# Convolution and pooling mixer plus gated MLP block with RMS norms

A Trainium2 kernel in Tile, and a series of changes to it. Each change is traced through the code, then its result is given.

The weights stream in as 364 units of [128, 1024]; each unit is loaded into a "raw" slot and split by ScalarE and VectorE into an F32R high part and low part, and TensorE forms three products per block in PSUM. `begin(u)` opens a unit: it keeps splits four units ahead through `ahead`, advances `clock`, calls due `late` functions, evacuates finished PSUM pairs from `waiting`, and spends `credit` on the first-in, first-out list `background`, which holds the 31-tap convolutions and the layer norm. During the mixer phase `pinned` keeps the compute engines in program order; tracked tile dependencies and slot releases order the engines against each other. `finish_background` empties both lists before `w_out` reads the layer-norm rows, and `gate` functions then feed `w_down`. The residual in `xT` is transposed in place by 32×32 blocks, so the last stage adds it in row layout and stores the output.

## The reference

~~~python
import jax, jax.numpy as jnp
from jax import lax
import numpy as np
D_MODEL = 2048
BATCH = 1
SEQ = 256
DEPTH = 1
CHUNK = 64
HEAD_DIM = 128
D_MIX = D_MODEL
W_A = 6 * HEAD_DIM
W_B = 6 * HEAD_DIM
N_POOL_GROUPS = 4
POOL_WINDOWS = (2, 4, 8, 16)
G_C = HEAD_DIM
W_C = N_POOL_GROUPS * G_C
D_IN_TOT = 3 * W_A + 2 * W_B + W_C
K_SHORT = 3
K_CONFORMER = 31
K_FFN = 3
D_FF = 5632
RMS_EPS = 1e-6
LN_EPS = 1e-5
kernel_name = "hybrid_conv_pool_streaming_trunk"
def rms_norm(x, g):
    xf = x.astype(jnp.float32)
    y = xf * lax.rsqrt(jnp.mean(xf * xf, axis=-1, keepdims=True) + RMS_EPS)
    return (y * g.astype(jnp.float32)).astype(x.dtype)
def layer_norm(x, g, b):
    xf = x.astype(jnp.float32)
    mu = jnp.mean(xf, axis=-1, keepdims=True)
    var = jnp.mean(jnp.square(xf - mu), axis=-1, keepdims=True)
    y = (xf - mu) * lax.rsqrt(var + LN_EPS)
    return (y * g.astype(jnp.float32) + b.astype(jnp.float32)).astype(x.dtype)
def causal_depthwise_conv(x, w):
    k, c = w.shape
    return lax.conv_general_dilated(
        x, w[:, None, :].astype(x.dtype),
        window_strides=(1,), padding=[(k - 1, 0)],
        dimension_numbers=("NWC", "WIO", "NWC"),
        feature_group_count=c)
def trailing_mean_minus_self(x, window):
    s = x.shape[1]
    xf = x.astype(jnp.float32)
    c = jnp.cumsum(xf, axis=1)
    c_shift = jnp.pad(c, ((0, 0), (window, 0), (0, 0)))[:, :s]
    counts = jnp.minimum(jnp.arange(1, s + 1, dtype=jnp.float32), float(window))[None, :, None]
    return ((c - c_shift) / counts - xf).astype(x.dtype)
def short_gated_conv_mixer(u_a, conv_w):
    b_gate, c_gate, v = jnp.split(u_a, 3, axis=-1)
    return b_gate * causal_depthwise_conv(c_gate * v, conv_w)
def conformer_conv_mixer(u_b, conv_w, conv_b, ln_g, ln_b):
    val, gate = jnp.split(u_b, 2, axis=-1)
    glu = val * jax.nn.sigmoid(gate)
    y = causal_depthwise_conv(glu, conv_w) + conv_b
    y = layer_norm(y, ln_g, ln_b)
    return jax.nn.silu(y)
def multiscale_pool_mixer(u_c, pool_w, pool_scale):
    bsz, s, _ = u_c.shape
    groups = u_c.reshape(bsz, s, N_POOL_GROUPS, G_C)
    pooled = jnp.stack(
        [trailing_mean_minus_self(groups[:, :, gi], w) for gi, w in enumerate(POOL_WINDOWS)],
        axis=2)
    mixed = jnp.einsum("bsgc,gcd->bsgd", pooled, pool_w)
    return mixed.reshape(bsz, s, W_C) * pool_scale
def conv_gated_mlp(h, w_up, conv_w, conv_b, w_down):
    up = h @ w_up
    up = causal_depthwise_conv(up, conv_w) + conv_b
    gate, val = jnp.split(up, 2, axis=-1)
    return (jax.nn.silu(gate) * val) @ w_down
def setup_inputs(seed: int = 0) -> dict:
    key = jax.random.key(seed)
    ks = jax.random.split(key, 20)
    f32 = jnp.float32
    nrm = lambda k, shape, scale: jax.random.normal(k, shape, f32) * scale
    gain = lambda k, shape: 1.0 + 0.05 * jax.random.normal(k, shape, f32)
    return {
        "x": jax.random.normal(ks[0], (BATCH, SEQ, D_MODEL), f32),
        "norm_mix_pre": gain(ks[1], (DEPTH, D_MODEL)),
        "norm_mix_post": gain(ks[2], (DEPTH, D_MODEL)),
        "norm_ffn_pre": gain(ks[3], (DEPTH, D_MODEL)),
        "norm_ffn_post": gain(ks[4], (DEPTH, D_MODEL)),
        "w_in": nrm(ks[5], (DEPTH, D_MODEL, D_IN_TOT), D_MODEL ** -0.5),
        "conv_a_w": nrm(ks[6], (DEPTH, K_SHORT, W_A), K_SHORT ** -0.5),
        "conv_b_w": nrm(ks[7], (DEPTH, K_CONFORMER, W_B), K_CONFORMER ** -0.5),
        "conv_b_bias": nrm(ks[8], (DEPTH, W_B), 0.01),
        "ln_b_gain": gain(ks[9], (DEPTH, W_B)),
        "ln_b_bias": nrm(ks[10], (DEPTH, W_B), 0.01),
        "pool_w": nrm(ks[11], (DEPTH, N_POOL_GROUPS, G_C, G_C), G_C ** -0.5),
        "pool_scale": 1.0 + 0.1 * jax.random.normal(ks[12], (DEPTH, W_C), f32),
        "w_out": nrm(ks[13], (DEPTH, D_MIX, D_MODEL), D_MIX ** -0.5),
        "w_up": nrm(ks[14], (DEPTH, D_MODEL, 2 * D_FF), D_MODEL ** -0.5),
        "conv_ffn_w": nrm(ks[15], (DEPTH, K_FFN, 2 * D_FF), K_FFN ** -0.5),
        "conv_ffn_bias": nrm(ks[16], (DEPTH, 2 * D_FF), 0.01),
        "w_down": nrm(ks[17], (DEPTH, D_FF, D_MODEL), D_FF ** -0.5),
    }
def reference(x, norm_mix_pre, norm_mix_post, norm_ffn_pre, norm_ffn_post,
              w_in, conv_a_w, conv_b_w, conv_b_bias, ln_b_gain, ln_b_bias,
              pool_w, pool_scale, w_out, w_up, conv_ffn_w, conv_ffn_bias, w_down):
    for l in range(DEPTH):
        h = rms_norm(x, norm_mix_pre[l])
        u = h @ w_in[l]
        u_a = u[..., :3 * W_A]
        u_b = u[..., 3 * W_A:3 * W_A + 2 * W_B]
        u_c = u[..., 3 * W_A + 2 * W_B:]
        y_a = short_gated_conv_mixer(u_a, conv_a_w[l])
        y_b = conformer_conv_mixer(u_b, conv_b_w[l], conv_b_bias[l], ln_b_gain[l], ln_b_bias[l])
        y_c = multiscale_pool_mixer(u_c, pool_w[l], pool_scale[l])
        y = jnp.concatenate([y_a, y_b, y_c], axis=-1) @ w_out[l]
        x = x + rms_norm(y, norm_mix_post[l])
        h = rms_norm(x, norm_ffn_pre[l])
        f = conv_gated_mlp(h, w_up[l], conv_ffn_w[l], conv_ffn_bias[l], w_down[l])
        x = x + rms_norm(f, norm_ffn_post[l])
    return x
_drawn_inputs = setup_inputs
def setup_inputs(seed=0):
    import zlib
    import numpy as np
    out = dict(_drawn_inputs(seed))
    spreads = {}
    factors = {'conv_b_bias': 6.861, 'ln_b_gain': 2.693, 'ln_b_bias': 22.232, 'conv_ffn_bias': 6.916}
    for name, (base, spread) in spreads.items():
        noise = np.random.default_rng([zlib.crc32(name.encode()), seed]).standard_normal(out[name].shape)
        drawn = base * np.exp(spread * noise) if base else spread * noise
        out[name] = __import__('jax').numpy.asarray(drawn.astype(out[name].dtype))
    for name, factor in factors.items():
        out[name] = (out[name] * factor).astype(out[name].dtype)
    return out
~~~

## The kernel

This version passes the check below.

~~~python
from contextlib import ExitStack
import concourse.bass as bass
import concourse.tile as tile
from concourse import mybir
from concourse.masks import make_identity
from concourse._compat import with_exitstack
F32 = mybir.dt.float32
F32R = mybir.dt.float32r
BF16 = mybir.dt.bfloat16
AF = mybir.ActivationFunctionType
ALU = mybir.AluOpType
P = 128
T = 256
D = 2048
KD = D // P
N_HEADS = 6
N_POOL = 4
K_B = 31
KF = 44
RMS_EPS = 1e-6
LN_EPS = 1e-5
WINDOWS = (2, 4, 8, 16)
_FIELDS = [
    ("g_mix", KD), ("g_post", KD), ("g_ffn", KD), ("ca", 3 * N_HEADS), ("cb", K_B * N_HEADS),
    ("cbb", N_HEADS), ("lng", N_HEADS), ("lnb", N_HEADS), ("ps", N_POOL), ("cf", 3 * 2 * KF),
    ("cfb", 2 * KF),
]
_AT, _n = {}, 0
for _name, _w in _FIELDS:
    _AT[_name] = _n
    _n += _w
NV = _n
GROUP_IN, GROUP_OUT, GROUP_UP = 4, 8, 8
IN_PAIRS = (
    [("head", i, (18 + i, 24 + i)) for i in range(N_HEADS)]
    + [("pool", g, (30 + g, 31 + g)) for g in range(0, N_POOL, 2)]
    + [
        x
        for i in range(0, N_HEADS, 2)
        for x in (
            ("cv", i, (6 + i, 12 + i)),
            ("cv", i + 1, (7 + i, 13 + i)),
            ("b", i, (i, i + 1)),
        )
    ]
)
IN_ORDER = [m for _, _, pair in IN_PAIRS for m in pair]
OUT_ORDER = [12, 13, 14, 15] + list(range(0, 12))
UP_ORDER = [x for j in range(KF) for x in (j, KF + j)]
NATURAL = list(range(KF))
PAD = 8
AHEAD = 4
SLOT, SPLIT, TAP = 11.2, 4.9, 1.65
LOAD = {"head": 2.8, "pool": 3.2, "cv": 3.2, "b": 2.8}
@with_exitstack
def trunk_kernel(ctx: ExitStack, tc, xt, vec, g_row, pool_w, w_in, w_out, w_up, w_down, out):
    nc = tc.nc
    const = ctx.enter_context(tc.tile_pool(name="const", bufs=1))
    units = ctx.enter_context(tc.tile_pool(name="units", bufs=5))
    psum = ctx.enter_context(tc.tile_pool(name="psum", bufs=3, space=bass.MemoryType.PSUM))
    psmall = ctx.enter_context(tc.tile_pool(name="psmall", bufs=2, space=bass.MemoryType.PSUM))
    stat = ctx.enter_context(tc.tile_pool(name="stat", bufs=2))
    stream = (
        [w_in[i] for i in range(68)]
        + [w_out[i] for i in range(32)]
        + [w_up[i] for i in range(176)]
        + [w_down[i] for i in range(88)]
    )
    raws, parts = {}, {}
    pinned, loading = [True], [True]
    def pin(ins, where=pinned):
        if where[0]:
            tc.keep_in_program_order(ins)
        return ins
    class InOrder:
        def __init__(self, engine):
            self.engine = engine
        def __getattr__(self, name):
            issue = getattr(self.engine, name)
            return lambda *a, **kw: pin(issue(*a, **kw))
    tensor, vector, scalar, gpsimd = (
        InOrder(e) for e in (nc.tensor, nc.vector, nc.scalar, nc.gpsimd)
    )
    def cut(pieces):
        n = 1024 // pieces
        return [slice(c * n, (c + 1) * n) for c in range(pieces)]
    def load(i, pieces=1):
        raws[i] = units.tile([P, 1024], F32, tag="raw", bufs=4, name=f"raw{i}")
        for s in cut(pieces):
            pin(nc.sync.dma_start(raws[i][:, s], stream[i][:, s]), loading)
    def split_hi(i, pieces=1, ahead=None):
        if i not in raws:
            load(i)
        hi = units.tile([P, 1024 + PAD], F32R, tag="whi", name=f"whi{i}")[:, :1024]
        lo = units.tile([P, 1024 + PAD], F32R, tag="wlo", name=f"wlo{i}")[:, :1024]
        parts[i] = (hi, lo)
        for j, s in enumerate(cut(pieces)):
            if ahead:
                ahead(j)
            pin(nc.scalar.activation(hi[:, s], raws[i][:, s], AF.Copy))
    def split_lo(i, pieces=1, ahead=None):
        raw = raws.pop(i)
        hi, lo = parts[i]
        for j, s in enumerate(cut(pieces)):
            if ahead:
                ahead(j)
            pin(nc.vector.tensor_tensor(
                lo[:, s], raw[:, s], hi[:, s].bitcast(F32), ALU.subtract
            ))
    done = [0]
    def ahead(i, fn=None):
        todo = range(done[0], min(i + AHEAD + 1, len(stream)))
        done[0] = max(done[0], todo.stop)
        for j in todo:
            split_hi(j)
            if fn:
                fn()
                fn = None
            split_lo(j)
        if fn:
            fn()
    background, late, waiting = [], [], []
    clock, closed, credit = [0], [False], [0.0]
    def work(cost, fn):
        background.append((cost, fn))
    def later(n, fn, cost=0):
        late.append((clock[0] + n, fn, cost))
    def begin(u):
        ahead(u)
        clock[0] += 1
        credit[0] = min(credit[0], TAP) + SLOT - SPLIT
        due = [e for e in late if e[0] <= clock[0]]
        for e in due:
            late.remove(e)
            credit[0] -= e[2]
            e[1]()
        while waiting:
            evacuate = waiting.pop(0)
            credit[0] -= evacuate[0]
            evacuate[1]()
        while background and not closed[0] and credit[0] >= background[0][0]:
            cost, fn = background.pop(0)
            credit[0] -= cost
            fn()
    def finish_background():
        while background or late:
            while background and not closed[0]:
                background.pop(0)[1]()
            if late:
                late.pop(0)[1]()
    xT = const.tile([P, KD, T], F32, name="xT")
    vec_sb = const.tile([P, NV], F32, name="vec_sb")
    n_first = 3 * KD
    def load_x(k, n, engine=nc.sync):
        src = xt[k // 4][:, (k % 4) * T : (k % 4 + n) * T]
        pin(engine.dma_start(xT[:, k : k + n].rearrange("p k t -> p (k t)"), src), loading)
    load_x(0, 1)
    scalar.dma_start(vec_sb[:, :n_first], vec[:, :n_first])
    load_x(1, 1, nc.scalar)
    load_x(2, 2, nc.scalar)
    load(0, 2)
    load(1, 2)
    for c in range(2, 4):
        load_x(2 * c, 2)
        load(c)
    idle = const.tile([P, P], BF16, name="idle")
    vector.memset(idle, 0.0)
    table = const.tile([P, 1], F32, name="table")
    scalar.activation(table, idle[:, :1], AF.Copy)
    def banks(name):
        return psum.tile([P, 2, 512], F32, tag="mm", name=name)
    def keep_busy(n):
        warm = banks("warm")[:, 0]
        for _ in range(n):
            tc.keep_in_program_order(
                tensor.matmul(
                    warm, idle, idle[:, None, :].to_broadcast([P, 4, P]), start=True, stop=True
                )
            )
    keep_busy(10)
    def v(name, i):
        return vec_sb[:, _AT[name] + i : _AT[name] + i + 1]
    ones = const.tile([P, P], F32, name="ones")
    gpsimd.memset(ones, 1.0)
    ident = const.tile([P, P], F32, name="ident")
    make_identity(nc, ident)
    mhalf = const.tile([P, 2], F32, name="mhalf")
    gpsimd.memset(mhalf, -0.5)
    def rsqrt(ssq, n, count, eps, name):
        m = stat.tile([P, n], F32, tag=f"m{n}", name=f"m_{name}")
        pin(nc.vector.tensor_scalar(m, ssq, 1.0 / count, eps, ALU.mult, ALU.add))
        r = stat.tile([P, n], F32, tag=f"r{n}", name=f"r_{name}")
        gpsimd.tensor_tensor(r, m, mhalf[:, :n], ALU.pow)
        return r
    def squares_by_token(parts_, name):
        ps = psmall.tile([P, 512], F32, tag="small", name=f"ss_{name}")
        cols = [(t, o) for t in parts_ for o in range(0, t.shape[-1], T)]
        for h in range(2):
            for n, (t, o) in enumerate(cols):
                tensor.matmul(
                    ps[:, h : h + 1], t[:, o + h * P : o + (h + 1) * P], ones[:, :1],
                    start=(n == 0), stop=(n == len(cols) - 1),
                )
        return ps[:, :2]
    def token_rsqrt(parts_, count, eps, name):
        return rsqrt(squares_by_token(parts_, name), 2, count, eps, name)
    def over_partitions(r, name):
        ps = psmall.tile([P, 512], F32, tag="small", name=f"bc_{name}")
        for h in range(2):
            tensor.matmul(
                ps[:, h * P : (h + 1) * P], r[:, h : h + 1].to_broadcast([P, P]), ident,
                start=True, stop=True,
            )
        return ps[:, :T]
    def product(ps, w_hi, w_lo, h, opens, last):
        terms = ((w_hi, h[:, 0]), (w_hi, h[:, 1]), (w_lo, h[:, 0]))
        for n, (w, x) in enumerate(terms):
            tensor.matmul(
                ps, w, x, start=opens and n == 0, stop=last and n == 2, skip_group_check=True
            )
    def wide_product(ps, w_hi, w_lo, h, opens, last):
        def by_lo():
            tensor.matmul(ps[:, :T], w_lo, h[:, 0], start=False, stop=False)
        if last:
            by_lo()
        tensor.matmul(ps, w_hi, h, start=opens, stop=last)
        if not last:
            by_lo()
    def mm_column(u0, ps, ht, order=NATURAL, wide=False):
        for h in range(2):
            begin(u0 + h)
            whi, wlo = parts.pop(u0 + h)
            for kk in range(8):
                k = 8 * h + kk
                c = slice(kk * P, (kk + 1) * P)
                args = (whi[:, c], wlo[:, c], ht[:, order[k]], k == 0, k == KD - 1)
                if wide:
                    wide_product(ps, *args)
                else:
                    product(ps[:, :T], *args)
    def mm_pair(u0, name, ht, order=NATURAL, wide=False):
        ps = banks(name)
        mm_column(u0, ps[:, 0], ht, order, wide)
        mm_column(u0 + 2, ps[:, 1], ht, order, wide)
        return ps if wide else ps[:, :, :T]
    def mm_group(u0, name, ht, n, before, order=NATURAL):
        pss = []
        for m in range(n // 4):
            ps = banks(f"{name}{m}")
            pss += [ps[:, j].rearrange("p (j t) -> p j t", j=2) for j in range(2)]
        rows = 8 // n
        for u in range(KD // rows):
            for kk in range(rows):
                before(rows * u + kk)
            begin(u0 + u)
            whi, wlo = parts.pop(u0 + u)
            for kk in range(rows):
                k = rows * u + kk
                for m in range(n):
                    c = slice((kk * n + m) * P, (kk * n + m + 1) * P)
                    product(
                        pss[m // 2][:, m % 2], whi[:, c], wlo[:, c], ht[:, order[k]],
                        k == 0 and m % 2 == 0, k == KD - 1,
                    )
        return pss
    def padded(pool, name, **kw):
        t = pool.tile([P, KD, 2 * T + PAD], F32R, name=name, **kw)
        return t[:, :, : 2 * T].rearrange("p k (j t) -> p k j t", j=2)
    def twice(t):
        return t[:, None, :].to_broadcast([P, 2, T])
    with tc.tile_pool(name="mix", bufs=1) as mix, tc.tile_pool(name="mixt", bufs=2) as mixt:
        h1 = padded(const, "h1", tag="ht")
        stats = {}
        sum_x = mix.tile([P, 512], F32, tag="sum", name="sum_x")
        def square_sum(src, total, first, name):
            sq = total
            if not first:
                sq = mixt.tile([P, 512], F32, tag="sq", name=name)
            pin(nc.scalar.activation(sq, src, AF.Square))
            if not first:
                gpsimd.tensor_tensor(total, total, sq, ALU.add)
        def two(t, kg):
            return t[:, 2 * kg : 2 * kg + 2].rearrange("p k t -> p (k t)")
        def make_hi(k, ht, gain):
            pin(nc.scalar.activation(ht[:, k, 0], xT[:, k], AF.Copy, scale=v(gain, k)))
        def make_lo(k, ht, gain):
            pin(nc.vector.scalar_tensor_tensor(
                ht[:, k, 1], xT[:, k], v(gain, k), ht[:, k, 0].bitcast(F32),
                ALU.mult, ALU.subtract,
            ))
        def step(n):
            ks = (2 * n, 2 * n + 1)
            if n:
                for k in ks:
                    make_hi(k, h1, "g_mix")
                split_hi(n, 2 if n < 3 else 1)
                for k in ks:
                    make_lo(k, h1, "g_mix")
                split_lo(n, 2 if n < 3 else 1)
            else:
                split_hi(0, 2, ahead=lambda j: make_hi(j, h1, "g_mix"))
                split_lo(0, 2, ahead=lambda j: make_lo(j, h1, "g_mix"))
            if 0 < n < 5:
                load_x(2 * n + 6, 2)
            square_sum(two(xT, n), sum_x, n == 0, f"sqx{n}")
            done[0] = n + 1
        def scales_a():
            stats["rx"] = token_rsqrt([sum_x], D, RMS_EPS, "x")
        def start(k):
            if k % 2 == 0:
                for n in range(done[0], min(k // 2 + AHEAD + 1, KD // 2)):
                    step(n)
            if k == KD - 4:
                later(2, scales_a)
                later(3, lambda: token_scales())
        first = mm_group(0, "in", h1, GROUP_IN, start)
        edge = mix.tile([P, N_POOL, 16], F32, name="edge")
        for g, w in enumerate(WINDOWS):
            for t in range(w - 1):
                gpsimd.memset(edge[:, g, t : t + 1], float(w) / (t + 1))
        pin(nc.sync.dma_start(vec_sb[:, n_first:], vec[:, n_first:]), loading)
        pw_sb = mix.tile([P, N_POOL, P], F32, name="pw_sb")
        pin(nc.sync.dma_start(pw_sb, pool_w.rearrange("g c d -> c g d")), loading)
        loading[0] = False
        y_t = padded(mix, "y_t")
        yo = mix.tile([P, KD, T], F32, name="yo")
        glu6 = mix.tile([P, N_HEADS, T], F32, name="glu6")
        acc6 = mix.tile([P, N_HEADS, 2, T], F32, name="acc6")
        totals = [mix.tile([P, T], F32, name=f"lnt{j}") for j in range(2)]
        def token_scales():
            bc = over_partitions(stats["rx"], "x")
            r_bc = mix.tile([P, T], F32, name="r_bc")
            scalar.activation(r_bc, bc, AF.Copy)
            rr_bc = mix.tile([P, T], F32, name="rr_bc")
            scalar.activation(rr_bc, bc, AF.Square)
            stats["r"], stats["rr"] = r_bc, rr_bc
        def keep(k, y):
            scalar.activation(y_t[:, k, 0], y, AF.Copy)
            vector.tensor_tensor(y_t[:, k, 1], y, y_t[:, k, 0].bitcast(F32), ALU.subtract)
        def tmp(name):
            return mixt.tile([P, T], F32, tag="t", bufs=7, name=name)
        heads = {}
        def head_glu(i, ps):
            vg = mixt.tile([P, 2, T], F32, tag="vg", name=f"vg{i}")
            vector.tensor_tensor(vg, ps, twice(stats["r"]), ALU.mult)
            scalar.activation(vg[:, 1], vg[:, 1], AF.Sigmoid)
            glu = glu6[:, i]
            gpsimd.tensor_tensor(glu, vg[:, 0], vg[:, 1], ALU.mult)
            acc = [acc6[:, i, j] for j in range(2)]
            cb = lambda s: v("cb", (K_B - 1 - s) * N_HEADS + i)
            def open_():
                scalar.activation(
                    acc[0], glu, AF.Identity, scale=cb(0), bias=v("cbb", i)
                )
                scalar.activation(acc[1], glu, AF.Copy, scale=cb(1))
            def tap(s):
                a, o = acc[s % 2], s - s % 2
                vector.scalar_tensor_tensor(
                    a[:, o:], glu[:, : T - o], cb(s), a[:, o:], ALU.mult, ALU.add
                )
            def close():
                gpsimd.tensor_tensor(
                    acc[0][:, 1:], acc[0][:, 1:], acc[1][:, : T - 1], ALU.add
                )
                if i:
                    a = heads[0][0] if i == 1 else totals[0]
                    gpsimd.tensor_tensor(totals[0], a, acc[0], ALU.add)
            heads[i] = acc
            def enqueue():
                work(0, open_)
                for s in range(2, K_B):
                    work(TAP, lambda s=s: tap(s))
                work(0, close)
            later(1, enqueue)
        def layer_norm():
            acc = [heads[i][0] for i in range(N_HEADS)]
            sq = [heads[i][1] for i in range(N_HEADS)]
            tot = totals
            def mean():
                closed[0] = True
                later(3, mean_product)
            def mean_product():
                ps = psmall.tile([P, 512], F32, tag="small", name="ln_mean")
                tensor.matmul(ps[:, :T], ones, tot[0], start=True, stop=True)
                mu = mix.tile([P, T], F32, name="mu")
                scalar.activation(mu, ps[:, :T], AF.Copy, scale=1.0 / (N_HEADS * P))
                stats["mu"] = mu
                closed[0] = False
            def centre(i):
                vector.tensor_tensor(acc[i], acc[i], stats["mu"], ALU.subtract)
                scalar.activation(sq[i], acc[i], AF.Square)
                if i:
                    a = sq[0] if i == 1 else tot[1]
                    gpsimd.tensor_tensor(tot[1], a, sq[i], ALU.add)
            def variance():
                closed[0] = True
                later(3, variance_product)
            def variance_product():
                stats["rl"] = token_rsqrt([tot[1]], N_HEADS * P, LN_EPS, "ln")
                later(1, spread)
            def spread():
                stats["ln"] = over_partitions(stats["rl"], "ln")
                closed[0] = False
            def finish(i):
                vector.tensor_tensor(acc[i], acc[i], stats["ln"], ALU.mult)
                scalar.activation(
                    acc[i], acc[i], AF.Silu, scale=v("lng", i), bias=v("lnb", i)
                )
                keep(N_HEADS + i, acc[i])
            work(0, mean)
            for i in range(N_HEADS):
                work(TAP, lambda i=i: centre(i))
            work(0, variance)
            for i in range(N_HEADS):
                work(2 * TAP, lambda i=i: finish(i))
        def pool_group(g, u):
            w = WINDOWS[g]
            pad = 16
            up = mixt.tile([P, pad + T], F32, tag="up", name=f"up{g}")
            gpsimd.memset(up[:, :pad], 0.0)
            vector.tensor_tensor(up[:, pad:], u, stats["r"], ALU.mult)
            s, step, at = up, 1, 0
            while step < w:
                n = mixt.tile([P, pad + T], F32, tag="t", bufs=7, name=f"win{g}_{step}")
                at += step
                gpsimd.tensor_tensor(
                    n[:, at:], s[:, at:], s[:, at - step : pad + T - step], ALU.add
                )
                s, step = n, 2 * step
            def close():
                vector.tensor_tensor(
                    s[:, pad : pad + w - 1], s[:, pad : pad + w - 1], edge[:, g, : w - 1],
                    ALU.mult,
                )
                pooled = tmp(f"pooled{g}")
                vector.scalar_tensor_tensor(
                    pooled, s[:, pad:], 1.0 / w, up[:, pad:], ALU.mult, ALU.subtract
                )
                later(4, lambda: product(pooled), 2)
            def product(pooled):
                ps = psmall.tile([P, 512], F32, tag="small", name=f"pool{g}")
                tensor.matmul(ps[:, :T], pw_sb[:, g], pooled, start=True, stop=True)
                k = 2 * N_HEADS + g
                scalar.activation(y_t[:, k, 0], ps[:, :T], AF.Copy, scale=v("ps", g))
                vector.scalar_tensor_tensor(
                    y_t[:, k, 1], ps[:, :T], v("ps", g), y_t[:, k, 0].bitcast(F32),
                    ALU.mult, ALU.subtract,
                )
            later(3, close, 3)
        def short_conv(i, ps):
            ca = lambda k: v("ca", k * N_HEADS + i)
            cv = tmp(f"cv{i}")
            vector.tensor_tensor(cv, ps[:, 0], stats["rr"], ALU.mult)
            vector.tensor_tensor(cv, ps[:, 1], cv, ALU.mult)
            a = tmp(f"sa{i}")
            scalar.activation(a, cv, AF.Copy, scale=ca(2))
            stats[f"a{i}"] = a
            def taps():
                for s in (1, 2):
                    vector.scalar_tensor_tensor(
                        a[:, s:], cv[:, : T - s], ca(2 - s), a[:, s:], ALU.mult, ALU.add
                    )
            later(1, taps, 2 * TAP)
        def short_gate(i, ps):
            br = mixt.tile([P, 2, T], F32, tag="vg", name=f"br{i}")
            vector.tensor_tensor(br, ps, twice(stats["r"]), ALU.mult)
            for j in range(2):
                gpsimd.tensor_tensor(br[:, j], br[:, j], stats.pop(f"a{i + j}"), ALU.mult)
            later(2, lambda: [keep(i + j, br[:, j]) for j in range(2)], 2 * TAP)
        def evacuate(kind, i, ps):
            if kind == "head":
                head_glu(i, ps)
                if i == N_HEADS - 1:
                    later(1, layer_norm)
            elif kind == "pool":
                for j in range(2):
                    pool_group(i + j, ps[:, j])
            elif kind == "cv":
                short_conv(i, ps)
            else:
                short_gate(i, ps)
        def wait_for(kind, i, ps):
            waiting.append((LOAD[kind], lambda: evacuate(kind, i, ps)))
        u0 = 8
        for (kind, i, _), ps in zip(IN_PAIRS, first):
            later(1, lambda kind=kind, i=i, ps=ps: evacuate(kind, i, ps), LOAD[kind])
        for kind, i, _ in IN_PAIRS[GROUP_IN // 2 :]:
            ps = mm_pair(u0, f"in_{kind}{i}", h1)
            u0 += 4
            wait_for(kind, i, ps)
        sum_y = mix.tile([P, 2, T], F32, tag="sum", name="sum_y")
        last_sq = mix.tile([P, T], F32, name="last_sq")
        def out_tiles(m, ps, n=2):
            sq = sum_y
            if m:
                sq = mixt.tile([P, 2, T], F32, tag="sq", name=f"sqy{m}")
            scalar.activation(sq[:, :n], ps[:, :n], AF.Square)
            if m:
                gpsimd.tensor_tensor(sum_y[:, :n], sum_y[:, :n], sq[:, :n], ALU.add)
            for j in range(n):
                scalar.activation(
                    yo[:, m + j], ps[:, j], AF.Copy, scale=v("g_post", m + j)
                )
        def mixing(k):
            if k == 10:
                finish_background()
        pss = mm_group(u0, "o", y_t, GROUP_OUT, mixing, OUT_ORDER)
        u0 += 16
        for n, ps in enumerate(pss):
            out_tiles(2 * n, ps)
        def most_squares():
            m = stat.tile([P, 2], F32, tag="m2y", name="m_y15")
            vector.tensor_scalar(
                m, squares_by_token([sum_y.rearrange("p j t -> p (j t)")], "y15"),
                1.0 / D, RMS_EPS, ALU.mult, ALU.add,
            )
            stats["m_y"] = m
        for m in range(GROUP_OUT, KD - 2, 2):
            out_tiles(m, mm_pair(u0, f"o{m}", y_t, OUT_ORDER))
            u0 += 4
        ps = banks("o14")
        mm_column(u0, ps[:, 0], y_t, OUT_ORDER)
        later(1, lambda: out_tiles(KD - 2, ps[:, :1, :T], 1))
        later(2, most_squares)
        last = banks("o15")[:, 0]
        mm_column(u0 + 2, last, y_t, OUT_ORDER)
        last = last[:, :T]
        u0 += 4
        pin(nc.scalar.activation(last_sq, last, AF.Square))
        m_y = stat.tile([P, 2], F32, tag="m2", name="m_y")
        ps = squares_by_token([last_sq], "y")
        pin(nc.vector.scalar_tensor_tensor(
            m_y, ps, 1.0 / D, stats["m_y"], ALU.mult, ALU.add
        ))
        r = stat.tile([P, 2], F32, tag="r2", name="r_y")
        gpsimd.tensor_tensor(r, m_y, mhalf, ALU.pow)
        keep_busy(5)
        r_y = over_partitions(r, "y")
        keep_busy(8)
        ahead(u0)
        pin(nc.scalar.activation(yo[:, KD - 1], last, AF.Copy, scale=v("g_post", KD - 1)))
        h2 = padded(const, "h2", tag="ht")
        sum_2 = const.tile([P, T], F32, name="sum_2")
        def scale_y(kg, ks=None):
            ks = ks or slice(2 * kg, 2 * kg + 2)
            r = r_y[:, None, :].to_broadcast([P, ks.stop - ks.start, T])
            pin(nc.vector.tensor_tensor(yo[:, ks], yo[:, ks], r, ALU.mult))
        def add_x(kg, ks=None):
            ks = ks or slice(2 * kg, 2 * kg + 2)
            pin(nc.vector.tensor_tensor(xT[:, ks], xT[:, ks], yo[:, ks], ALU.add))
            for k in range(ks.start, ks.stop):
                make_hi(k, h2, "g_ffn")
        def parts_of(kg):
            for k in (2 * kg, 2 * kg + 1):
                make_lo(k, h2, "g_ffn")
        def weave(k):
            ahead(u0 + k, lambda: elementwise(k))
        def elementwise(k):
            kg, odd = divmod(k, 2)
            if k == 0:
                for j in range(2):
                    scale_y(0, slice(j, j + 1))
                    add_x(0, slice(j, j + 1))
                    make_lo(j, h2, "g_ffn")
            if not odd:
                if kg < 7:
                    scale_y(kg + 1)
                    add_x(kg + 1)
            else:
                if kg < 7:
                    parts_of(kg + 1)
                sq = mixt.tile([P, 2, T], F32, tag="sq", name=f"sq2{kg}")
                pin(nc.scalar.activation(sq, xT[:, 2 * kg : 2 * kg + 2], AF.Square))
                for j in range(2):
                    a = (sq[:, 0], sum_2)[kg > 0]
                    if kg or j:
                        gpsimd.tensor_tensor(sum_2, a, sq[:, j], ALU.add)
        first = mm_group(u0, "up", h2, GROUP_UP, weave)
        u0 += 16
        pinned[0] = False
    with tc.tile_pool(name="ffn", bufs=1) as ffn, tc.tile_pool(name="ffnt", bufs=2) as ffnt:
        g_hi = ffn.tile([P, KF, T], F32R, name="g_hi")
        g_lo = ffn.tile([P, KF, T], F32R, name="g_lo")
        r2_bc = ffn.tile([P, T], F32, name="r2_bc")
        def scales():
            r_2 = token_rsqrt([sum_2], D, RMS_EPS, "x2")
            later(1, lambda: nc.scalar.activation(r2_bc, over_partitions(r_2, "x2"), AF.Copy))
            for i, n in enumerate((1, 2, 4, 6)):
                later(n, lambda i=i: gate(i, first[i]))
        later(1, scales)
        blocks = {}
        def transpose_blocks(c):
            t = units.tile([P, 4, T], F32, tag="raw", bufs=4, name=f"blocks{c}")
            blocks[c] = t
            tc.keep_in_program_order(nc.vector.transpose(
                t.rearrange("p k t -> p (k t)"),
                xT[:, 4 * c : 4 * c + 4].rearrange("p k t -> p (k t)"),
            ))
        def move_blocks(c, a):
            for b in range(4):
                src = blocks[c].rearrange("p k (h t) -> p (k h) t", h=2)
                dst = xT[:, 4 * c : 4 * c + 4].rearrange("p k (h t) -> p (k h) t", h=2)
                nc.sync.dma_start(
                    dst[32 * b : 32 * b + 32, :, 32 * a : 32 * a + 32],
                    src[32 * a : 32 * a + 32, :, 32 * b : 32 * b + 32],
                )
        def conv3(u, m, name):
            cf = lambda k: v("cf", k * 2 * KF + m)
            a = ffnt.tile([P, T], F32, tag=name, name=f"{name}{m}")
            nc.scalar.activation(a, u, AF.Identity, scale=cf(2), bias=v("cfb", m))
            for s in (1, 2):
                nc.vector.scalar_tensor_tensor(
                    a[:, s:], u[:, : T - s], cf(2 - s), a[:, s:], ALU.mult, ALU.add
                )
            return a
        def gate(j, ps):
            u = ffnt.tile([P, 2, T], F32, tag="u", name=f"u{j}")
            if ps.shape[-1] == T:
                nc.vector.tensor_tensor(u, ps, twice(r2_bc), ALU.mult)
            else:
                nc.scalar.activation(u, ps[:, :, T:], AF.Copy)
                nc.vector.tensor_tensor(u, ps[:, :, :T], u, ALU.add)
                nc.vector.tensor_tensor(u, u, twice(r2_bc), ALU.mult)
            a = conv3(u[:, 0], j, "cg")
            nc.scalar.activation(a, a, AF.Silu)
            b = conv3(u[:, 1], KF + j, "cv")
            nc.gpsimd.tensor_tensor(a, a, b, ALU.mult)
            nc.scalar.activation(g_hi[:, j], a, AF.Copy)
            nc.vector.tensor_tensor(g_lo[:, j], a, g_hi[:, j].bitcast(F32), ALU.subtract)
        n_first = GROUP_UP // 2
        for j in range(n_first, KF):
            ps = mm_pair(u0, f"gv{j}", h2, wide=True)
            u0 += 4
            if j == n_first:
                later(4, lambda ps=ps: gate(n_first, ps))
            elif j == n_first + 1:
                later(1, lambda ps=ps: gate(n_first + 1, ps))
            else:
                gate(j, ps)
            if 4 <= j < 28:
                c, at = divmod(j - 4, 6)
                if at == 0:
                    transpose_blocks(c)
                elif at < 5:
                    move_blocks(c, at - 1)
        tail_sb = const.tile([P, 4, D], F32, tag="ht", name="tail_sb")
        yg = [tail_sb[:, h] for h in range(2)]
        g_post, junk = tail_sb[:, 2], tail_sb[:, 3]
        nc.scalar.dma_start(g_post, g_row.to_broadcast([P, D]))
        ssq = [stat.tile([P, 4], F32, name=f"ssq{h}", tag=f"ssq{h}") for h in range(2)]
        def mm_rows(u, kg, pss, halves=(0, 1)):
            ahead(u)
            whi, wlo = parts[u]
            for j in range(2):
                k = 2 * kg + j
                w1, w2 = whi[:, j * 512 : (j + 1) * 512], wlo[:, j * 512 : (j + 1) * 512]
                for h in halves:
                    s = slice(h * P, (h + 1) * P)
                    nc.tensor.matmul(pss[h], g_hi[:, k, s], w1, start=(k == 0), stop=False)
                    nc.tensor.matmul(pss[h], g_hi[:, k, s], w2, start=False, stop=False)
                    nc.tensor.matmul(pss[h], g_lo[:, k, s], w1, start=False, stop=(k == KF - 1))
        def square_block(nb, h, ps):
            c = slice(nb * 512, (nb + 1) * 512)
            nc.scalar.activation(
                junk[:, c], ps, AF.Square, accum_out=ssq[h][:, nb : nb + 1]
            )
        def gain_block(nb, h, ps):
            c = slice(nb * 512, (nb + 1) * 512)
            nc.vector.tensor_tensor(yg[h][:, c], ps, g_post[:, c], ALU.mult)
        n_kg = KF // 2
        tail = 4
        for nb in range(4):
            pair = banks(f"d{nb}")
            ps = [pair[:, h] for h in range(2)]
            for kg in range(n_kg - (tail if nb == 3 else 0)):
                mm_rows(u0 + nb * n_kg + kg, kg, ps)
            if nb < 3:
                for h in range(2):
                    square_block(nb, h, ps[h])
                    gain_block(nb, h, ps[h])
        mean3 = []
        for h in range(2):
            s = stat.tile([P, 1], F32, tag="s1", name=f"s{h}")
            nc.vector.tensor_reduce(s, ssq[h][:, :3], mybir.AxisListType.X, ALU.add)
            m = stat.tile([P, 1], F32, tag="m3", name=f"mean3{h}")
            nc.vector.tensor_scalar(m, s, 1.0 / D, RMS_EPS, ALU.mult, ALU.add)
            mean3.append(m)
        def x2(h, k, n):
            return xT[:, k : k + n, h * P : (h + 1) * P]
        def by_tile(t):
            return t.rearrange("p (k c) -> p k c", c=P)
        for h in range(2):
            for kg in range(n_kg - tail, n_kg):
                mm_rows(u0 + 3 * n_kg + kg, kg, ps, (h,))
            square_block(3, h, ps[h])
            m = stat.tile([P, 1], F32, tag="m1", name=f"m_f{h}")
            nc.vector.tensor_scalar(
                m, ssq[h][:, 3:4], 1.0 / D, mean3[h], ALU.mult, ALU.add
            )
            r = stat.tile([P, 1], F32, tag="r1", name=f"r_f{h}")
            nc.gpsimd.tensor_tensor(r, m, mhalf[:, :1], ALU.pow)
            gain_block(3, h, ps[h])
            for k, n in ((0, 4), (4, 4), (8, 4), (12, 4)):
                c = slice(k * P, (k + n) * P)
                y = by_tile(yg[h][:, c])
                if k == 8:
                    nc.scalar.activation(y, y, AF.Copy, scale=r)
                    nc.gpsimd.tensor_tensor(y, y, x2(h, k, n), ALU.add)
                else:
                    nc.vector.scalar_tensor_tensor(y, y, r, x2(h, k, n), ALU.mult, ALU.add)
                nc.sync.dma_start(out[h * P : (h + 1) * P, c], yg[h][:, c])
def _lay_out(np, i):
    f = np.ascontiguousarray
    x = i["x"].reshape(T, D)
    xt = f(x.reshape(T, 4, 4, P).transpose(1, 3, 2, 0).reshape(4, P, 4 * T))
    cols = lambda a, n: a.reshape(-1, n, P).transpose(2, 0, 1).reshape(P, -1)
    vec = f(np.concatenate([
        cols(i["norm_mix_pre"][0], KD), cols(i["norm_mix_post"][0], KD),
        cols(i["norm_ffn_pre"][0], KD), cols(i["conv_a_w"][0], N_HEADS),
        cols(i["conv_b_w"][0], N_HEADS), cols(i["conv_b_bias"][0], N_HEADS),
        cols(i["ln_b_gain"][0], N_HEADS), cols(i["ln_b_bias"][0], N_HEADS),
        cols(i["pool_scale"][0], N_POOL), cols(i["conv_ffn_w"][0], 2 * KF),
        cols(i["conv_ffn_bias"][0], 2 * KF),
    ], axis=1))
    def by_columns(w, order, group, rows=None):
        t = w.reshape(KD, P, -1, P)
        if rows is not None:
            t = t[rows]
        n = 8 // group
        head = t[:, :, order[:group]].reshape(KD // n, n, P, group, P).transpose(0, 2, 1, 3, 4)
        tail = t[:, :, order[group:]].reshape(2, 8, P, -1, P).transpose(3, 0, 2, 1, 4)
        return f(np.concatenate([head.reshape(-1, P, 1024), tail.reshape(-1, P, 1024)]))
    w_down = i["w_down"][0].reshape(KF // 2, 2, P, 4, 512).transpose(3, 0, 2, 1, 4)
    return {
        "xt": xt, "vec": vec, "g_row": f(i["norm_ffn_post"]), "pool_w": f(i["pool_w"][0]),
        "w_in": by_columns(i["w_in"][0], IN_ORDER, GROUP_IN),
        "w_out": by_columns(i["w_out"][0], NATURAL[:KD], GROUP_OUT, OUT_ORDER),
        "w_up": by_columns(i["w_up"][0], UP_ORDER, GROUP_UP),
        "w_down": f(w_down.reshape(88, P, 1024)),
    }
def kernel(**inputs):
    import numpy as np
    import concourse.bacc as bacc
    from concourse.bass_utils import run_bass_kernel_spmd as run
    laid = _lay_out(np, {k: np.asarray(a) for k, a in inputs.items()})
    nc = bacc.Bacc("TRN2", target_bir_lowering=False, num_devices=1)
    args, arrays = [], {}
    for name, a in laid.items():
        arrays[f"in_{name}"] = a
        args.append(nc.dram_tensor(f"in_{name}", a.shape, mybir.dt.from_np(a.dtype), kind="ExternalInput").ap())
    args.append(nc.dram_tensor("out_0", (T, D), F32, kind="ExternalOutput").ap())
    with tile.TileContext(nc, schedule_with_timeline_sim=True) as tc:
        trunk_kernel(tc, *args)
    r = run(nc, [arrays], core_ids=[0])
    return np.asarray(r.results[0]["out_0"]).reshape(1, T, D)
~~~

## The check

Each version is built for the chip and then run in the instruction-level simulator with its race detector on. The run must end, and the outputs must be finite and agree with the reference within bounds. A version can fail by a data race (a PSUM bank conflict among them), a semaphore race, a deadlock, NaN or inf, wrong values, a read of memory that it has not written, or a refusal by the build. The simulator fills memory that was never written with NaN and refuses most reads of bytes that still belong to an earlier tile. Tile gives a tile its slot at its first write; tiles of one tag take their slots in the order in which the code first writes them, while other ready work may be reordered; a deadlock over slots is found when the kernel is built.

## Change 1, to the kernel above

~~~diff
--- before.py
+++ after.py
@@ -584,10 +584,14 @@
         r2_bc = ffn.tile([P, T], F32, name="r2_bc")
         def scales():
             r_2 = token_rsqrt([sum_2], D, RMS_EPS, "x2")
-            later(1, lambda: nc.scalar.activation(r2_bc, over_partitions(r_2, "x2"), AF.Copy))
+            later(1, lambda: spread(r_2))
             for i, n in enumerate((1, 2, 4, 6)):
                 later(n, lambda i=i: gate(i, first[i]))
-        later(1, scales)
+        def spread(r_2):
+            bc = over_partitions(r_2, "x2")
+            pinned[0] = False
+            nc.scalar.activation(r2_bc, bc, AF.Copy)
+        later(2, scales)
         blocks = {}
         def transpose_blocks(c):
             t = units.tile([P, 4, T], F32, tag="raw", bufs=4, name=f"blocks{c}")
@@ -632,13 +636,13 @@
             ps = mm_pair(u0, f"gv{j}", h2, wide=True)
             u0 += 4
             if j == n_first:
-                later(4, lambda ps=ps: gate(n_first, ps))
+                later(5, lambda ps=ps: gate(n_first, ps))
             elif j == n_first + 1:
-                later(1, lambda ps=ps: gate(n_first + 1, ps))
+                later(2, lambda ps=ps: gate(n_first + 1, ps))
             else:
                 gate(j, ps)
-            if 4 <= j < 28:
-                c, at = divmod(j - 4, 6)
+            if 8 <= j < 32:
+                c, at = divmod(j - 8, 6)
                 if at == 0:
                     transpose_blocks(c)
                 elif at < 5:
@@ -671,7 +675,7 @@
         tail = 4
         for nb in range(4):
             pair = banks(f"d{nb}")
-            ps = [pair[:, h] for h in range(2)]
+            ps = [pair[:, 0], (banks(f"d{nb}b") if nb == 3 else pair)[:, 1]]
             for kg in range(n_kg - (tail if nb == 3 else 0)):
                 mm_rows(u0 + nb * n_kg + kg, kg, ps)
             if nb < 3:
~~~

The change runs `scales` one unit later, writes `r2_bc` in a new `spread`, delays two `gate` calls and the `transpose_blocks`/`move_blocks` steps, and gives the second half of the last `w_down` block its own `banks` tile. Two things are to be checked: whether `r2_bc` is written before every `gate` that reads it, and whether the "mm" slots are released in time for `gv5`, `gv6` and `d3b`.

`later(2, scales)` is called when the eight-column `w_up` group has ended; call that clock N. At N+2 `scales` queues `spread` for N+3 and then `gate` on `first[0]` to `first[3]` for N+3, N+4, N+6 and N+8. `begin` calls due entries in list order, so `spread` precedes the first `gate`; `gv4` and `gv5` are gated at N+9 and N+10. `nc.scalar.activation(r2_bc, bc, AF.Copy)` therefore stands before every reader, and each `gate` waits on that write.

The "mm" tag has 3 slots, filled by `up0`, `up1` and `gv4`. `gv5` is first written after `begin` at N+5, past the `up0` gates at N+3 and N+4. `gv6` starts after N+9, past the `up1` gates at N+6 and N+8, and `gv7` after N+13, past `gv4` at N+9. `d3` and `d3b` need the slots of `d0` and `d1`, whose `square_block` and `gain_block` calls stand before `d3`. Every release comes earlier in the code than the write that needs it.

Verdict: it passes the check.

Result: the version passed the check.

## Change 2, to the kernel above

~~~diff
--- before.py
+++ after.py
@@ -128,7 +128,7 @@
     def begin(u):
         ahead(u)
         clock[0] += 1
-        credit[0] = min(credit[0], TAP) + SLOT - SPLIT
+        credit[0] = min(credit[0], 0) + SLOT - SPLIT
         due = [e for e in late if e[0] <= clock[0]]
         for e in due:
             late.remove(e)
@@ -471,7 +471,7 @@
             if kind == "head":
                 head_glu(i, ps)
                 if i == N_HEADS - 1:
-                    later(1, layer_norm)
+                    layer_norm()
             elif kind == "pool":
                 for j in range(2):
                     pool_group(i + j, ps[:, j])
~~~

The change stops `begin` from carrying unspent `credit` into the next unit and calls `layer_norm` directly when the last head is evacuated, instead of one unit later. Two things are to be checked: whether head 5's `open_`, `tap` and `close` entries stand in `background` ahead of `mean` and `centre`, and whether `finish_background` completes every `finish(i)` before `y_t[:, 6:12]` is multiplied.

`head_glu(5, ps)` ends with `later(1, enqueue)`, and only `enqueue` appends head 5's `open_`, 29 `tap` entries and `close`. Head 5 leaves `waiting` at clock 25, so its `enqueue` is due at clock 26. `layer_norm()` runs at clock 25, right after `head_glu` returns, and appends `mean`, six `centre`, `variance` and six `finish` entries. `background.pop(0)` takes the oldest entry, so all fourteen run ahead of head 5's `open_`.

`centre(5)` issues `vector.tensor_tensor(acc[i], acc[i], stats["mu"], ALU.subtract)`, which reads `acc6[:, 5, 0]`. The first write of that part is the `scalar.activation` in head 5's `open_`, later in the code, so the read meets unwritten bytes. `mean_product` comes earlier and uses `totals[0]` without head 5; that is a wrong mean, but its bytes are written, so the illegal read is met first.

`finish_background` does run every `finish(i)` at `k == 10`, before that unit's products, yet `finish(5)` works on what `centre(5)` left.

Verdict: it reads memory that it has not written, or goes out of bounds.

Result: the version read memory that it had not written, or went out of bounds.

~~~text
RuntimeError: Attempt to read data for sbuf tensor acc6_483 (id: 65) accessed memory that's uninitialized
~~~

## Change 3, to the kernel above

~~~diff
--- before.py
+++ after.py
@@ -128,7 +128,7 @@
     def begin(u):
         ahead(u)
         clock[0] += 1
-        credit[0] = min(credit[0], TAP) + SLOT - SPLIT
+        credit[0] = min(credit[0], 0) + SLOT - SPLIT
         due = [e for e in late if e[0] <= clock[0]]
         for e in due:
             late.remove(e)
@@ -689,9 +689,23 @@
             return xT[:, k : k + n, h * P : (h + 1) * P]
         def by_tile(t):
             return t.rearrange("p (k c) -> p k c", c=P)
+        def rows(h, k, n):
+            return out[h * P : (h + 1) * P, k * P : (k + n) * P]
+        def add_up(h, k, n, r):
+            c = slice(k * P, (k + n) * P)
+            y = by_tile(yg[h][:, c])
+            nc.vector.scalar_tensor_tensor(y, y, r, x2(h, k, n), ALU.mult, ALU.add)
+            nc.sync.dma_start(rows(h, k, n), yg[h][:, c])
+        diag = stat.tile([P, P], F32, tag="diag", bufs=1, name="diag")
         for h in range(2):
             for kg in range(n_kg - tail, n_kg):
                 mm_rows(u0 + 3 * n_kg + kg, kg, ps, (h,))
+            by_te = ((11, 3), (14, 2)) if h else ()
+            sums = []
+            for k, n in by_te:
+                t = psmall.tile([P, 512], F32, tag="small", name=f"sum{k}")[:, : n * P]
+                nc.tensor.matmul(by_tile(t), ident, x2(h, k, n), start=True, stop=False)
+                sums.append(t)
             square_block(3, h, ps[h])
             m = stat.tile([P, 1], F32, tag="m1", name=f"m_f{h}")
             nc.vector.tensor_scalar(
@@ -700,15 +714,16 @@
             r = stat.tile([P, 1], F32, tag="r1", name=f"r_f{h}")
             nc.gpsimd.tensor_tensor(r, m, mhalf[:, :1], ALU.pow)
             gain_block(3, h, ps[h])
-            for k, n in ((0, 4), (4, 4), (8, 4), (12, 4)):
+            if h:
+                nc.scalar.activation(diag, ident, AF.Copy, scale=r)
+            for k, n in ((0, 4), (4, 4), (8, 3)) if h else ((0, 4), (4, 4), (8, 4), (12, 4)):
+                add_up(h, k, n, r)
+            for (k, n), t in zip(by_te, sums):
                 c = slice(k * P, (k + n) * P)
-                y = by_tile(yg[h][:, c])
-                if k == 8:
-                    nc.scalar.activation(y, y, AF.Copy, scale=r)
-                    nc.gpsimd.tensor_tensor(y, y, x2(h, k, n), ALU.add)
-                else:
-                    nc.vector.scalar_tensor_tensor(y, y, r, x2(h, k, n), ALU.mult, ALU.add)
-                nc.sync.dma_start(out[h * P : (h + 1) * P, c], yg[h][:, c])
+                nc.tensor.matmul(t, diag, yg[h][:, c], start=False, stop=True)
+                nc.scalar.activation(yg[h][:, c], t, AF.Copy)
+            if h:
+                nc.scalar.dma_start(rows(h, 11, 5), yg[h][:, 11 * P :])
 def _lay_out(np, i):
     f = np.ascontiguousarray
     x = i["x"].reshape(T, D)
~~~

The change drops the carry of unspent `credit` and, for the second half of the rows, forms the last five output tiles by accumulating `ident` and `diag` products in PSUM. Two things are to be checked: whether the `diag` product adds to the `x2` product kept in each `sum` tile, and whether `yg[h][:, 11 * P :]` holds all five finished tiles when its DMA reads it.

Each `sum` tile is `[P, 512]` in F32, one 2 KiB PSUM bank, and the "small" tag has 2 slots, so `sum11` and `sum14` hold separate banks. The `ident` matmul with `start=True` writes `x2` into 384 or 256 columns and sets their written bits. No other matmul enters these banks before `nc.tensor.matmul(t, diag, yg[h][:, c], start=False, stop=True)` on the same columns. The Trainium skill's page on PSUM says that a matmul without the first flag adds where the bit is set. `diag` holds `r` on its diagonal, so the tile becomes `x2` plus `r` times `yg`.

For `h` = 1, `add_up` covers tiles 0 to 10. The two `nc.scalar.activation(yg[h][:, c], t, AF.Copy)` calls write columns 1408 to 1791 and 1792 to 2047, all 640 columns of the last slice. The DMA is traced after both and waits on both.

The `credit` cap moves no entry within `background`, and `finish_background` empties the list at `k == 10`.

Verdict: it passes the check.

Result: the version passed the check.

## Change 4, to the kernel above

~~~diff
--- before.py
+++ after.py
@@ -84,9 +84,11 @@
     def cut(pieces):
         n = 1024 // pieces
         return [slice(c * n, (c + 1) * n) for c in range(pieces)]
-    def load(i, pieces=1):
+    def load(i, pieces=1, between=None):
         raws[i] = units.tile([P, 1024], F32, tag="raw", bufs=4, name=f"raw{i}")
-        for s in cut(pieces):
+        for j, s in enumerate(cut(pieces)):
+            if j and between:
+                between()
             pin(nc.sync.dma_start(raws[i][:, s], stream[i][:, s]), loading)
     def split_hi(i, pieces=1, ahead=None):
         if i not in raws:
@@ -126,7 +128,6 @@
     def later(n, fn, cost=0):
         late.append((clock[0] + n, fn, cost))
     def begin(u):
-        ahead(u)
         clock[0] += 1
         credit[0] = min(credit[0], TAP) + SLOT - SPLIT
         due = [e for e in late if e[0] <= clock[0]]
@@ -134,6 +135,7 @@
             late.remove(e)
             credit[0] -= e[2]
             e[1]()
+        ahead(u)
         while waiting:
             evacuate = waiting.pop(0)
             credit[0] -= evacuate[0]
~~~

The change moves `ahead(u)` in `begin` below the loop over due `late` functions and gives `load` an optional `between` callback that no caller passes. Two things are to be checked: whether `parts[u]` is filled before the matmuls of unit `u` take it, and whether the pinned order of due functions and splits leaves no cyclic wait over the `raw`, `whi` and `wlo` slots.

`parts[u]` is set in `split_hi(u)`, which `ahead` calls for every index from `done[0]` to `u + AHEAD`. `begin(u)` still contains `ahead(u)`, and `mm_column` and `mm_group` call `parts.pop` only after `begin` returns; `mm_rows` calls `ahead(u)` itself. The entry exists before each unit's matmuls. `ahead` neither reads `clock` nor calls `later`, so the same functions fall due.

The "whi" and "wlo" tags have 5 slots, enough for units `u` to `u + 4`. `split_hi(u + 4)` waits for the matmuls of unit `u - 1`, which stand before `begin(u)` in the code. The "raw" tag has 4 slots, and a raw tile is released by its own `split_lo`. The due functions now stand ahead of the splits on the pinned engines, but they take none of these slots and wait only on results and slot releases of earlier code. Every wait points backward, so no circle closes. With `between` at `None`, `load` issues the same DMAs.

Verdict: it passes the check.

Result: the version passed the check.
